# A change to a kernel

A Trainium2 kernel in raw Bass. Each change is traced through the code before it is run; then its result is given, and at the end why.

## The inputs

From the reference program:

~~~python
D_MODEL = 1024
BATCH = 1
SEQ = 256
DEPTH = 2
HEAD_DIM = 64
HEADS_A = 8
HEADS_B = 8
HEADS_C = 8
WIDTH = HEADS_A * HEAD_DIM
N_BRANCH = 3
ROPE_DIM = HEAD_DIM // 4
ROPE_THETA = 500000.0
MOBA_BLOCK = 256
MOBA_TOPK = 3
MOBA_Q_CHUNK = 32
IDX_HEADS = 8
IDX_DIM = 64
DSA_TOPK_MAX = 256
Q_BLOCK = 128
RMS_EPS = 1e-6
SECTION_SIZES = (
    WIDTH, WIDTH, WIDTH, WIDTH,
    WIDTH, WIDTH, WIDTH, WIDTH,
    WIDTH, WIDTH, WIDTH, WIDTH,
    IDX_HEADS * IDX_DIM, IDX_DIM, IDX_HEADS,
    HEADS_C,
    N_BRANCH * D_MODEL,
)
D_IN = sum(SECTION_SIZES)
SPLIT_POINTS = tuple(int(v) for v in np.cumsum(SECTION_SIZES)[:-1])
CTX_LEN = 256
GRID_W = 64
D_FF = 2816
N_MOD = 9
EPS = 1e-6
ROPE_BASE = 10000.0
MLA_HEADS = 8
MLA_NOPE = 64
MLA_ROPE = 32
MLA_V = 64
MLA_Q_LORA = 384
MLA_KV_LORA = 256
CONV_CH = 512
CONV_WIDTH = 31
GQA_HEADS = 8
GQA_KV_HEADS = 2
NA_HEADS = 8
WIN_H = 8
WIN_W = 16
EVEN_KV_COLS = MLA_KV_LORA + MLA_ROPE
EVEN_CONV_OFF = EVEN_KV_COLS + MLA_Q_LORA
def setup_inputs(seed=0):
    out = dict(first_inputs(seed))
    for name, value in second_inputs(seed + 1).items():
        if name != "x":
            out[name + "_2"] = value
    return out
def setup_inputs(seed=0):
    import zlib
    import numpy as np
    out = dict(_drawn_inputs(seed))
    spreads = {}
    factors = {'norm_gain': 3.953,
     'l0_mod_b_2': 3.499,
     'l0_ffn1_norm_2': 8.0,
     'l0_mix_norm_2': 8.0,
     'l0_mla_q_norm_2': 8.0,
     'l0_mla_w_uq_2': 3.094,
     'l0_mla_kv_norm_2': 8.0,
     'l0_mla_q_gain_2': 8.0,
     'l0_mla_k_gain_2': 8.0,
     'l0_conv_glu_b_2': 28.393,
     'l0_conv_dw_b_2': 27.893,
     'l0_conv_ln_g_2': 36.499,
     'l0_conv_ln_b_2': 41.616,
     'l0_ffn2_norm_2': 8.0,
     'l1_mod_b_2': 4.111,
     'l1_ffn1_norm_2': 8.0,
     'l1_mix_norm_2': 8.0,
     'l1_gqa_q_gain_2': 8.0,
     'l1_gqa_k_gain_2': 21.458,
     'l1_na_q_gain_2': 8.0,
     'l1_na_k_gain_2': 23.554,
     'l1_na_rpb_2': 64.0,
     'l1_ffn2_norm_2': 32.73}
    for name, (base, spread) in spreads.items():
        noise = np.random.default_rng([zlib.crc32(name.encode()), seed]).standard_normal(out[name].shape)
        drawn = base * np.exp(spread * noise) if base else spread * noise
        out[name] = __import__('jax').numpy.asarray(drawn.astype(out[name].dtype))
    for name, factor in factors.items():
        out[name] = (out[name] * factor).astype(out[name].dtype)
    return out
~~~

## The kernel

This version passes the check below. Parts that the changes do not touch are left out, as marked.

~~~python
from contextlib import ExitStack, contextmanager
import numpy as np
import concourse.bass as bass
from concourse import mybir
from concourse.alu_op_type import AluOpType as ALU
ACT = mybir.ActivationFunctionType
F32 = mybir.dt.float32
F32R = mybir.dt.float32r
AX_X = mybir.AxisListType.X
P = 128
D = 1024
KD = D // P
SEQ = 256
CTX = 256
TOK = SEQ + CTX
# ... lines 16 to 22 left out
KH = KF // 2
KH_X = KD // 2
N_MOD = 9
MT = N_MOD * KD
TAPS = 31
PAD = TAPS // 2
YW = SEQ + 2 * PAD
# ... lines 30 to 37 left out
BANK = 512
PARTS = 4
LAG = 3
GROUPS = 4
GW = P // GROUPS
# ... lines 43 to 51 stand in the diff
MODS = {}
for place, n_mods in MOD_PLACES:
    done = sum(len(m) for m in MODS.values())
    MODS[place] = [divmod(c, MT // 2) for c in range(done, done + n_mods)]
assert sum(n for _, n in MOD_PLACES) == MT
BATCHES = {}
for place in MODS:
    BATCHES.setdefault("b2.0.heads" if place in ("b2.0.conv", "b2.0.uq") else place, []).extend(MODS[place])
# ... lines 60 to 84 left out
        for at, kind in ((1, "mean"), (2, "center"), (3, "square"), (4, "var"), (5, "root"), (6, "invert"), (7, "scale")):
# ... lines 86 to 89 left out
        for at, c in ((6, 0), (8, 1)):
# ... lines 91 to 95 left out
        for at, c in ((4, 0), (6, 1)):
            out[at].append(("split", 1, c))
    return out
def weight_plan():
    plan = []
    def mods(place):
        plan.extend((f"mod{l}", 1, KD * 256) for l, _ in MODS[place])
    def fill(nm):
        for kind, l, _ in sum(fillers(nm), []):
# ... lines 105 to 113 left out
    for l in range(2):
        for br in range(2):
            for part in "qkvg":
# ... lines 117 to 119 left out
                else:
                    plan.append((f"b1.{l}.{part}{br}", 2, KD * 256))
        plan += [(f"b1.{l}.qi", 2, KD * 256), (f"b1.{l}.misc", 1, KD * 144)]
        for part in "qkvg":
            plan.append((f"b1.{l}.{part}2", 2, KD * 256))
        fill(f"b1.{l}.att")
        plan += [(f"b1.{l}.branch", 6, KW * 512), (f"b1.{l}.out", 4, KD * 256)]
    for l in range(2):
        ffn(f"b2.{l}.ffn1", f"b2.{l}.n1")
# ... lines 129 to 135 stand in the diff
            plan += [("b2.0.ukv", 1, 2 * 1024)] + between[5:7]
            mods("b2.0.heads")
        else:
            plan += [("b2.1.in", 8, KD * 256)]
            mods("b2.1.heads")
            plan += [("b2.1.in", 1, KD * 256)]
        fill(f"b2.{l}.att")
        plan += [(f"b2.{l}.out", 4, KD * 256)]
# ... lines 144 to 150 left out
    at, out = 0, {}
# ... lines 152 to 161 left out
PARAM, N_PARAM = columns(
# ... lines 163 to 165 left out
    + [("q_norm", 3), ("kv_norm", 2), ("q_gain_n", 1), ("q_gain_r", 1), ("k_gain_n", 1), ("k_gain_r", 1),
       ("glu_b", 8), ("dw_w", 4 * TAPS), ("dw_b", 4), ("ln_g", 4), ("ln_b", 4),
       ("gq_gain", 1), ("gk_gain", 1), ("nq_gain", 1), ("nk_gain", 1), ("cond", 2 * KD)])
SEMAPHORES = (
# ... lines 170 to 176 stand in the diff
        self.labels, self.strides, self.turns, self.banks = {}, {}, {}, {}
class Engine:
    def __init__(self, book, sems):
        self.book, self.sems = book, sems
# ... lines 181 to 183 left out
    def step(self, sem, label=None):
        n = self.count[sem.name] = self.count.get(sem.name, 0) + 1
        self.last = (sem.name, n, self.loop_name)
        for name in (label, self.next_label):
            if name is not None:
                assert name not in self.book.labels, name
                self.book.labels[name] = self.last
        self.next_label = None
        if self.loop_name is None:
            return n
        return self.turn * self.stride(self.loop_name, sem.name) + n
    def name_last(self, label):
        self.book.labels[label] = self.last
    def name_next(self, label):
        self.next_label = label
    def stride(self, loop, sem):
        return self.book.before.strides[loop, sem] if self.book.before else 1
    def at(self, label, shift=0, it=None):
        sem, n, loop = self.book.before.labels[label]
        if loop is None:
            return self.sems[sem], n
        stride = self.stride(loop, sem)
        if it is None and loop == self.loop_name:
            return self.sems[sem], self.turn * stride + (n + shift * stride)
        return self.sems[sem], n + (self.book.before.turns[loop] - 1 if it is None else it) * stride
    def new(self, label, shift=0, it=None):
        if self.book.before is None:
            return False
        sem, n, loop = self.book.before.labels[label]
        if self.loop_name is not None:
            return loop == self.loop_name or self.seen.get(sem, 0) < n
        value = self.at(label, shift, it)[1]
        if self.seen.get(sem, 0) >= value:
            return False
        self.seen[sem] = value
        return True
    @contextmanager
    def loop(self, engine, name, turns, first=0):
        before = dict(self.count)
# ... lines 223 to 231 left out
    def bank(self, label):
        return self.book.before.banks[label] if self.book.before else 0
def program(nc, book, weights, d_const, d_param, d_x, d_ctx, d_bias, d_out):
    plan = weight_plan()
# ... lines 236 to 246 left out
    with ExitStack() as ctx:
        def sb(name, shape):
            return ctx.enter_context(nc.sbuf_tensor(name, shape, F32))
        SLAB = 31880
        slab_at = (nc.sbuf_base + 63) // 64 * 64
        slab = sb("slab", [P, SLAB])
# ... lines 253 to 272 left out
        csil = sb("csil", [P, KD, 2 * GW - 2])
        mods = sb("mods", [P, 2, MT, 2])
        mscale = sb("mscale", [P, KD, 2])
        warm = sb("warm", [P, 1])
        mod_rows = sb("mod_rows", [P, 256])
        AREAS = ((2 * KD * TOK, 2 * KD * TOK + 2 * KH * TOK), (2 * KD * TOK + 2 * KH * TOK + PARTS * KH * P, SLAB))
        psum = ctx.enter_context(nc.psum_tensor("psum", [P, BANKS, BANK], F32))
        sems = {n: ctx.enter_context(nc.semaphore(n)) for n in SEMAPHORES}
# ... lines 281 to 293 stand in the diff
            return cst[:, at:at + n]
        def R(name, i=0, n=None):
            at, m = PARAM[name]
            return prm[:, at + i:at + (m if n is None else i + n)]
        class Space:
            def __init__(self):
                self.at = [a for a, _ in AREAS]
            def take(self, *shape, area=0):
                n = int(np.prod(shape))
                v = slab[:, self.at[area]:self.at[area] + n]
                self.at[area] += n
                assert self.at[area] <= AREAS[area][1], (area, self.at)
                if len(shape) == 2:
                    v = v.rearrange("p (a b) -> p a b", a=shape[0])
                if len(shape) == 3:
                    v = v.rearrange("p (a b c) -> p a b c", a=shape[0], b=shape[1])
                return v
# ... lines 311 to 337 left out
            if j < 6:
                return more_gates[:, 2 * j - 8:2 * j - 6, :]
            return (qT[0], kT[0], qT[1])[(j - 6) // 2][:, 2 * (j % 2):2 * (j % 2) + 2, :]
        s2 = Space()
# ... lines 342 to 350 stand in the diff
        m_kr = s2.take(TOK)
        m_v = s2.take(4, WIDTH, area=1)
# ... lines 353 to 358 stand in the diff
        s3 = Space()
        g_ck = s3.take(TOK)
        g_cv = s3.take(4, P)
        g_nk = s3.take(4, TOK)
# ... lines 363 to 527 left out
        def _(sp):
            E = Engine(book, sems)
            sp.dma_start(prm[:, :], d_param).then_inc(s_first, 16)
            sp.dma_start(cst[:, 0:EARLY], d_const[:, 0:EARLY]).then_inc(s_first, 16)
            for i in range(2):
                sp.dma_start(x[:, KH_X * i:KH_X * i + KH_X, 0:SEQ], d_x[:, KH_X * i:KH_X * i + KH_X, :]).then_inc(s_x, 16)
            for c, s in enumerate(stage_of):
# ... lines 535 to 541 left out
                if k >= lead + SLOTS:
                    if k > lead + SLOTS:
                        continue
                    with E.loop(sp, s, turns, first=1) as it:
                        for u in range(SLOTS):
                            if E.new(f"w{first + lead + u}", shift=-1):
                                sp.wait_ge(*E.at(f"w{first + lead + u}", shift=-1))
# ... lines 549 to 552 left out
                if c >= SLOTS:
                    label, turn = used(c - SLOTS)
                    if E.new(label, it=turn):
                        sp.wait_ge(*E.at(label, it=turn))
                sp.dma_start(slot_of(c)[:, 0:w], weights[s][base, :, :]).then_inc(landed[c % SLOTS], 16)
                if s == "b1.0.k0" and k == 1:
# ... lines 559 to 564 stand in the diff
                    for r in range(4):
                        for hh in range(HEADS):
                            q, part = divmod(r, 2)
                            sp.dma_start(
                                g_bias[HD * part:HD * part + HD, 2 * hh + q, :].rearrange("c (j k) -> c j k", j=4),
                                d_bias[hh, 7 - r:11 - r, :, :].rearrange("j c k -> c j k")).then_inc(s_bias, 16)
            if E.new("last.h7"):
                sp.wait_ge(*E.at("last.h7"))
            sp.dma_start(d_out, x[:, :, 0:SEQ]).then_inc(s_out, 16)
            sp.wait_ge(s_out, 16)
        @block.tensor
        def _(pe):
            E = Engine(book, sems)
            state = dict(c=0, bank=0, o=0, rotating=BANKS, held=[])
            occupant = {}
            def take(label, rotating=None, fixed=None):
                rotating = rotating or state["rotating"]
                b = state["bank"] % rotating if fixed is None else fixed
                if fixed is None:
                    state["bank"] = (b + 1) % rotating
                if b in occupant:
                    if E.new(occupant[b] + "'"):
                        pe.wait_ge(*E.at(occupant[b] + "'"))
                occupant[b] = label
                book.banks[label] = b
                return psum[:, b, :]
            def next_chunk():
                c = state["c"]
                state["c"] += 1
                pe.wait_ge(landed[c % SLOTS], 16 * (c // SLOTS + 1))
                return c, slot_of(c)
            def product(out, lhsT, rhs, k, n):
                return nc.tensor.matmul(out, lhsT, rhs, start=(k == 0), stop=(k == n - 1))
            def features(nm, c, w, cols, rhs, N, tiles, first=0, rotating=None):
                per = BANK // N
                wv = w[:, 0:len(rhs) * cols].rearrange("p (k n) -> p k n", n=cols)
# ... lines 601 to 614 left out
            def features3(nm, c, rhs, N, tiles, first=0, rotating=None, close=True):
                per = BANK // N
                lo = mixer_lo(c)
                for t in range(tiles):
# ... lines 619 to 624 left out
                    for k, (r_hi, r_lo, ready) in enumerate(rhs):
                        if t == 0 and ready:
                            if E.new(ready):
                                pe.wait_ge(*E.at(ready))
# ... lines 629 to 635 left out
            def first_features(names, rhs, N):
                per = BANK // N
                accs, chunks = {}, {}
                for k, i in FIRST:
# ... lines 640 to 645 left out
                    r_hi, r_lo, ready = rhs[k]
# ... lines 647 to 693 left out
            def tokens(nm, c, w, cols, a, b, lhs, ntok, first=0, close=True):
                n = b - a
                per = BANK // n
                wv = w[:, 0:len(lhs) * cols].rearrange("p (k n) -> p k n", n=cols)
# ... lines 698 to 726 left out
            def norm(nm, summed_before=0):
# ... lines 728 to 744 left out
                mm.then_inc(summed, 1)
# ... lines 746 to 750 left out
            def context_sums(k):
# ... lines 752 to 758 left out
                mm.then_inc(summed, 1)
# ... lines 760 to 762 left out
            def joint_sums(some):
# ... lines 764 to 766 left out
                for k in some:
# ... lines 768 to 775 left out
                    mm.then_inc(summed, 1)
                    E.step(summed, f"joint.c{k}")
            def joint_norm(nm):
# ... lines 779 to 789 left out
                mm.then_inc(summed, 1)
# ... lines 791 to 796 left out
                for j in range(2):
                    row = C("ident")[0:2 * GW, GW * j:GW * j + 1].broadcast_to([2 * GW, P])
                    mm = product(acc[:, P * j:P * j + P], row, rs[0:2 * GW, P:2 * P], 0, 1)
                mm.then_inc(summed, 1)
                E.step(summed, "final.rs")
            def rotate(nm, view, mat, ready, N):
                acc = take(nm)
                if E.new(ready):
                    pe.wait_ge(*E.at(ready))
# ... lines 806 to 827 stand in the diff
                n = len(units)
                rotating = ROTATING - bool(MODS[nm])
                for t in range(n + 3):
                    if t < n:
                        u = units[t]
                        for ready in heads_ready(nm, u):
                            if E.new(ready):
                                pe.wait_ge(*E.at(ready))
# ... lines 836 to 856 left out
                    for kind, l, c in fill[t]:
# ... lines 858 to 861 left out
                        if kind == "merge":
                            chunk, w = next_chunk()
# ... lines 864 to 913 left out
            def conv_sums(what):
                acc = take(f"b2.0.conv.{what}", ROTATING - 1)
                for t in range(4):
                    ready = f"b2.0.conv.{'y' if what == 'mean' else 'sq'}{t}"
# ... lines 918 to 922 left out
            def conv_spread(what):
                acc = take(f"b2.0.conv.{what}", ROTATING - 1)
                ready = "b2.0.conv.mean'" if what == "center" else "b2.0.conv.root"
# ... lines 926 to 929 left out
            def modulation(l, m, bank=7):
                place, i = PLACE_OF[l, m]
                if place == "b2.0.heads" or place in UNITS:
                    bank = ROTATING - 1
                c, w = next_chunk()
                if E.new("cond"):
                    pe.wait_ge(*E.at("cond"))
                if i == 0:
                    state["rows"] = take(f"rows.{place}", fixed=bank)
                acc = state["rows"]
                wv = w[:, 0:KD * 256].rearrange("p (k n) -> p k n", n=256)
                per = KD // GROUPS
                for a in range(per):
                    for j in range(GROUPS):
                        k = per * j + a
                        mm = product(acc[GW * j:GW * j + GW, 0:256], csil[:, k, GW - 2 - 2 * i:2 * GW - 2 - 2 * i], wv[:, k, :],
                                     per * i + a, per * len(BATCHES[place]))
                E.name_next(f"w{c}")
                mm.then_inc(modulation_multiplied, 1)
                E.step(modulation_multiplied, f"modrow{l}.{m}")
                if i == len(BATCHES[place]) - 1:
                    E.name_last(f"rows.{place}")
# ... lines 952 to 959 left out
            def ffn(nm, nn, N, then=None):
# ... lines 961 to 996 left out
                for half in range(2):
# ... lines 998 to 1023 left out
                    for o in range(KD):
# ... lines 1025 to 1029 left out
                        ready = [3 * (tile + k + 1) for k in range(KH)] if o == 0 else None
# ... lines 1031 to 1059 left out
            def spread_pieces(nm, i):
                pieces, spreads, _, roots = head_norms(nm)
# ... lines 1062 to 1161 left out
            rhs = normed("b2.0.nm", TOK)
            state["rotating"] = 7
            for j in range(7):
                if j == 5:
# ... lines 1166 to 1173 stand in the diff
                if j > 1:
                    c, w = next_chunk()
                    features3("b2.0.in", c, rhs, TOK, 2, first=2 * j)
                if 1 <= j <= 3:
                    sum_piece("b2.0.lora", 2 * j - 2)
                    sum_piece("b2.0.lora", 2 * j - 1)
            def up_tile(label, view, wv, cols, rhs):
                acc = take(label)
                for k, (r, ready) in enumerate(rhs):
                    if E.new(ready):
                        pe.wait_ge(*E.at(ready))
# ... lines 1185 to 1187 left out
            mods_left = list(MODS["b2.0.uq"])
            q_low = [(m_cq[:, k, :], f"b2.0.lora.cq{k}.n") for k in range(3)]
            for t in range(6):
                if t % 3 == 0:
                    c, w = next_chunk()
                    wv = w[:, 0:3 * 384].rearrange("p (k n) -> p k n", n=384)
# ... lines 1194 to 1203 left out
            wv = w[:, 0:2048].rearrange("p (k n) -> p k n", n=1024)
# ... lines 1205 to 1213 left out
            mods_left = list(MODS["b2.0.heads"])
# ... lines 1215 to 1257 left out
            mods_left = list(MODS["b2.1.heads"])
# ... lines 1259 to 1280 left out
        def _(act):
            E = Engine(book, sems)
            A = nc.scalar.activation
            def bank(label, N=BANK):
                if E.new(label):
                    act.wait_ge(*E.at(label))
                return psum[:, E.bank(label), 0:N]
            def norm(nm, ahead=None):
# ... lines 1289 to 1302 left out
                A(rs[:, 0:N // GROUPS], sum_bank(nm, N // GROUPS), ACT.Sqrt, scale=1.0 / D,
                  bias=C("eps")).then_inc(rooted, 1)
# ... lines 1305 to 1317 left out
            def joint_norm(ahead):
# ... lines 1319 to 1335 left out
                A(rs[0:2 * GW, P:2 * P], psum[0:2 * GW, E.bank("joint.sum"), 0:P], ACT.Sqrt, scale=1.0 / D,
                  bias=C("eps")[0:2 * GW, :]).then_inc(rooted, 1)
# ... lines 1338 to 1355 left out
            def modulate(nm, l, which, N, ahead):
                if E.new(f"{nm}.mscale"):
                    act.wait_ge(*E.at(f"{nm}.mscale"))
                for k in range(KD):
                    if E.new(f"{nm}.t{k}"):
                        act.wait_ge(*E.at(f"{nm}.t{k}"))
                    for g in range(N // SEQ):
                        v = squares[:, k % 4, SEQ * g:SEQ * g + SEQ]
                        A(v, v, ACT.Identity, scale=mscale[:, k, g:g + 1],
                          bias=mods[:, l, 24 * which + k, g:g + 1]).then_inc(shifted, 1)
# ... lines 1366 to 1378 left out
            def attention(nm):
# ... lines 1380 to 1382 left out
                for t in range(n + 3):
# ... lines 1384 to 1386 left out
                    if t < n:
                        u = units[t]
                        G = len(u["blocks"])
                        for i in range(2):
# ... lines 1391 to 1393 left out
                            for g, (a, w) in enumerate(u["blocks"]):
                                at = G * i + g
                                A(probs[:, t % 3, BANK * i + a:BANK * i + a + w], src[:, a:a + w], ACT.Exp,
                                  bias=stat[:, t % 4, at:at + 1],
# ... lines 1398 to 1486 left out
            def root(nm):
                _, _, scale, roots = head_norms(nm)
# ... lines 1489 to 1512 left out
            for l in range(2):
# ... lines 1514 to 1557 left out
                A(fz[:, 3, :], fz[:, 2, :], ACT.Ln, bias=C("one")).then_inc(copied, 1)
# ... lines 1559 to 1577 left out
            projections = chunks_of["b2.0.in"]
# ... lines 1579 to 1589 left out
            for i, t in enumerate(CONV_ORDER):
                for half in range(2):
                    lab = f"b2.0.in.{6 + 2 * i + half}"
                    A((m_gate if half else m_ca)[:, t, :], bank(lab), ACT.Sigmoid if half else ACT.Identity,
                      bias=R("glu_b", 4 * half + t, 1)).then_inc(copied, 1)
                    act.wait_ge(copied, E.step(copied, lab + "'"))
                if i == 0:
# ... lines 1597 to 1606 stand in the diff
                act.wait_ge(copied, E.step(copied, lab + "'"))
                square_piece("b2.0.heads", t)
            for t in range(4):
                lab = f"b2.0.ukv.{t}"
                A(m_kn[:, t, :], bank(lab), ACT.Copy).then_inc(copied, 1)
# ... lines 1612 to 1639 left out
            projections = chunks_of["b2.1.in"]
# ... lines 1641 to 1683 left out
            ffn("b2.1.ffn2", SEQ, "b2.1.n2")
        @block.gpsimd
        def _(pool):
            E = Engine(book, sems)
# ... lines 1688 to 1696 stand in the diff
                src, wk = m_y[:, i, :, k:k + SEQ], R("dw_w", TAPS * i + k, 1)
                if k == 0:
                    nc.gpsimd.tensor_scalar(out, src, wk, R("dw_b", i, 1), ALU.mult, ALU.add).then_inc(pool_tap_added, 1)
                else:
                    nc.gpsimd.tensor_scalar(term, src, wk, 1.0, ALU.mult, ALU.mult).then_inc(pool_tap_added, 1)
                    pool.wait_ge(pool_tap_added, E.step(pool_tap_added))
                    nc.gpsimd.tensor_tensor(out, out, term, ALU.add).then_inc(pool_tap_added, 1)
# ... lines 1704 to 1717 stand in the diff
            V = nc.vector
            def bank(label, N=BANK):
                if E.new(label):
                    dve.wait_ge(*E.at(label))
                return psum[:, E.bank(label), 0:N]
            def norm(nm, gain=None, to=None, ahead=None):
# ... lines 1724 to 1729 left out
                V.reciprocal(rs[:, 0:N // GROUPS], rs[:, 0:N // GROUPS]).then_inc(normed, 1)
# ... lines 1731 to 1734 left out
            def joint_norm(nm, ahead):
# ... lines 1736 to 1740 left out
                V.tensor_copy(rs[0:2 * GW, 0:P], acc[0:2 * GW, P:2 * P]).then_inc(normed, 1)
                dve.wait_ge(normed, E.step(normed))
                V.scalar_tensor_tensor(out=rs[0:2 * GW, 0:P], in0=acc[0:2 * GW, 0:P], scalar=EPS, in1=rs[0:2 * GW, 0:P],
                                       op0=ALU.mult, op1=ALU.add).then_inc(normed, 1)
# ... lines 1745 to 1751 left out
                V.reciprocal(rs[0:2 * GW, P:2 * P], rs[0:2 * GW, P:2 * P]).then_inc(normed, 1)
# ... lines 1753 to 1759 left out
                for k in range(KD):
                    V.scalar_tensor_tensor(out=x[:, k, 0:SEQ], in0=x[:, k, 0:SEQ], scalar=R("final", k, 1), in1=scale,
                                           op0=ALU.mult, op1=ALU.mult).then_inc(normed, 1)
                    dve.wait_ge(normed, E.step(normed, "final.rs'" if k == KD - 1 else None))
            def scaled(nm, gain, to, ahead):
                N = NORM_N[nm]
                scale = psum[:, E.bank(f"{nm}.rs"), 0:N]
                for k in range(KD + 2):
# ... lines 1768 to 1775 left out
                    if k < KD:
                        if to == "joint":
                            V.scalar_tensor_tensor(out=squares[:, k % 4, 0:SEQ], in0=x[:, k, 0:SEQ], scalar=gain[:, k:k + 1],
                                                   in1=scale[:, 0:SEQ], op0=ALU.mult, op1=ALU.mult).then_inc(normed, 1)
# ... lines 1780 to 1797 left out
            def split_chunk(c):
                for i in range(2):
                    split_piece(c, i)
# ... lines 1801 to 1827 left out
            def attention(nm):
# ... lines 1829 to 1831 left out
                for t in range(n + 3):
                    if t < n:
                        u = units[t]
                        G, st = len(u["blocks"]), stat[:, t % 4, :]
                        for i, lane in enumerate(u["lanes"]):
# ... lines 1837 to 1845 left out
                            if u["kind"] == "fox":
                                for g, (a, w) in enumerate(u["blocks"]):
                                    V.scalar_tensor_tensor(out=S[:, a:a + w], in0=S[:, a:a + w],
                                                           scalar=cq[:, g, lane["head"]:lane["head"] + 1],
                                                           in1=C("causal")[:, a:a + w], op0=ALU.add, op1=ALU.add).then_inc(probs_ready, 1)
# ... lines 1851 to 1861 left out
                    if 1 <= t <= n:
# ... lines 1863 to 1869 left out
                        for i in range(2):
                            for g, (a, w) in enumerate(u["blocks"]):
                                pv, at = probs[:, v % 3, BANK * i + a:BANK * i + a + w], 8 + G * i + g
                                V.tensor_scalar(pv, pv, st[:, at:at + 1], None, ALU.mult).then_inc(probs_ready, 1)
# ... lines 1874 to 1881 left out
                    if t >= 3:
# ... lines 1883 to 1886 left out
                        if u["last"]:
                            o = bank(state["ol"], SEQ)
                            if u["gate"] is not None:
                                V.tensor_tensor(u["dst"], o, u["gate"], ALU.mult).then_inc(probs_ready, 1)
                            else:
                                hi, lo = u["dst"]
                                V.tensor_copy(hi, o).then_inc(probs_ready, 1)
                                dve.wait_ge(probs_ready, E.step(probs_ready))
                                V.tensor_tensor(lo, o, hi.bitcast(F32), ALU.subtract).then_inc(probs_ready, 1)
# ... lines 1896 to 1903 stand in the diff
                    V.tensor_scalar(out, src, wk, R("dw_b", i, 1), ALU.mult, ALU.add).then_inc(tap_added, 1)
                else:
                    V.scalar_tensor_tensor(out=out, in0=src, scalar=wk, in1=out, op0=ALU.mult, op1=ALU.add)\
                        .then_inc(tap_added, 1)
                dve.wait_ge(tap_added, E.step(tap_added, f"b2.0.conv.y{i}" if k == TAPS - 1 else None))
# ... lines 1909 to 1919 left out
            def ffn(nm, l, N, which, ahead=None):
                def hidden(half, i, turn=None):
# ... lines 1922 to 1936 left out
                    V.tensor_tensor(s_m, s_m, psum[:, q % BANKS, 0:N], ALU.mult).then_inc(hidden_written, 1)
# ... lines 1938 to 1941 left out
                def add(half, o):
                    q = piece_number(nm, half, 2 * KH + o)
                    dve.wait_ge(piece_multiplied, q + 1)
                    for g in range(N // SEQ):
                        xv = x[:, o, SEQ * g:SEQ * g + SEQ]
                        V.scalar_tensor_tensor(out=xv, in0=psum[:, q % BANKS, SEQ * g:SEQ * g + SEQ], scalar=mscale[:, o, g:g + 1],
                                               in1=xv, op0=ALU.mult, op1=ALU.add).then_inc(ffn_added, 1)
# ... lines 1949 to 2025 left out
            for l in range(2):
# ... lines 2027 to 2104 left out
                for a in (0, HD):
                    V.tensor_scalar(csT[a:a + 8, :], b[a:a + 8, 0:SEQ], -1.0, None, ALU.mult).then_inc(combined, 1)
# ... lines 2107 to 2111 left out
                for n in range(3):
                    for j in range(2):
                        for i in range(2):
# ... lines 2115 to 2121 left out
                            V.scalar_tensor_tensor(out=mg if n == 0 else gt, in0=gt, scalar=1.0, in1=b,
                                                   op0=ALU.add, op1=ALU.mult).then_inc(combined, 1)
# ... lines 2124 to 2127 left out
                for j in range(4):
                    lab = f"{nm}.out{j}.0"
                    xv = x[:, 2 * j:2 * j + 2, 0:SEQ]
                    V.scalar_tensor_tensor(out=xv, in0=bank(lab).rearrange("p (a b) -> p a b", a=2), scalar=0.5, in1=xv,
                                           op0=ALU.mult, op1=ALU.add).then_inc(combined, 1)
# ... lines 2133 to 2142 left out
            projections = chunks_of["b2.0.in"]
            if E.new("b2.0.ffn1_out.x7"):
                dve.wait_ge(*E.at("b2.0.ffn1_out.x7"))
            V.memset(m_y.rearrange("p a b c -> p (a b c)"), 0.0).then_inc(combined, 1)
            dve.wait_ge(combined, E.step(combined))
            def glu(t):
# ... lines 2149 to 2151 left out
                V.tensor_tensor(m_y[:, t, :, PAD:PAD + SEQ], m_ca[:, t, :].rearrange("p (g s) -> p g s", g=2),
                                m_gate[:, t, :].rearrange("p (g s) -> p g s", g=2), ALU.mult).then_inc(combined, 1)
                dve.wait_ge(combined, E.step(combined, f"b2.0.conv.glu{t}"))
            V.tensor_scalar(R("q_gain_n", 0, 2), R("q_gain_n", 0, 2), 96 ** -0.5, None, ALU.mult).then_inc(combined, 1)
            dve.wait_ge(combined, E.step(combined))
            for half in ("ln_g", "ln_b"):
                V.tensor_scalar(R(half), R(half), 0.5, None, ALU.mult).then_inc(combined, 1)
                dve.wait_ge(combined, E.step(combined))
            for n in (2, 3, 4):
                split_chunk(projections[n])
            glu(3)
            invert("b2.0.lora")
            for i in range(3):
# ... lines 2165 to 2179 stand in the diff
                if i == 3:
                    rope_pieces("b2.0.heads")
            attention("b2.0.att")
            def add_mixer(nm, l, groups, per, ahead=None):
                add_mod_bias(l, 20, 24)
                for i in range(KD):
# ... lines 2186 to 2195 left out
                    for g in range(groups):
                        xv = x[:, i, SEQ * g:SEQ * g + SEQ]
                        lab = f"{nm}.out.{i // per}'" if g == groups - 1 and i % per == per - 1 else None
                        V.scalar_tensor_tensor(out=xv, in0=b[:, off + SEQ * g:off + SEQ * g + SEQ],
                                               scalar=mods[:, l, 40 + i, g:g + 1], in1=xv,
                                               op0=ALU.mult, op1=ALU.add).then_inc(mixer_added, 1)
# ... lines 2202 to 2215 left out
            projections = chunks_of["b2.1.in"]
            for n in (2, 3, 4, 5):
                split_chunk(projections[n])
            for gain in ("nq_gain", "gq_gain"):
                V.tensor_scalar(R(gain), R(gain), HD ** -0.5, None, ALU.mult).then_inc(combined, 1)
                dve.wait_ge(combined, E.step(combined))
            dve.wait_ge(s_bias, 16 * 4 * HEADS)
            for i in range(2 * HEADS):
                q = i % 2
                V.tensor_tensor(g_bias[:, i, :], g_bias[:, i, :], C("window")[:, SEQ * q:SEQ * q + SEQ], ALU.add).then_inc(combined, 1)
# ... lines 2226 to 2291 left out
    return np.concatenate([out[n] for n in CONST], 1)
def lay_out(I):
    W = {}
    for l in range(2):
# ... lines 2296 to 2307 left out
        W[f"mod{l}"] = chunked(g("mod_w"), 256)
        for f in ("ffn1", "ffn2"):
            w2 = g(f + "_w_in").reshape(D, 2, KF, P).transpose(0, 2, 1, 3).reshape(D, 2 * D_FF)
            w2 = chunked(w2, 256)
            W[f"b2.{l}.{f}_first"], W[f"b2.{l}.{f}_in0"], W[f"b2.{l}.{f}_in1"] = w2[:1], w2[1:KH], w2[KH:]
            for half in range(2):
                W[f"b2.{l}.{f}_out{half}"] = chunked(g(f + "_w_out")[KH * P * half:KH * P * (half + 1)], P)
# ... lines 2315 to 2320 stand in the diff
    u = I["l0_mla_w_ukv_2"].reshape(256, HEADS, 2, HD).transpose(0, 2, 1, 3).reshape(256, 1024)
    W["b2.0.ukv"] = chunked(u, 1024)
    W["b2.0.out"] = chunked(I["l0_w_out_2"], 256)
    w = I["l1_w_in_2"]
    pairs = [j for i in range(4) for j in (i, i + 4)]
    cq = w[:, 1280:1792].reshape(D, HEADS, HD)[:, pairs].reshape(D, WIDTH)
    W["b2.1.in"] = chunked(np.concatenate([w[:, 0:128], w[:, 256:768], w[:, 128:256], cq, w[:, 1792:], w[:, 768:1280]], 1), 256)
# ... lines 2328 to 2351 left out
    for n, (_, w_) in PARAM.items():
        assert prm[n].shape == (P, w_), (n, prm[n].shape)
    wide = np.pad(I["l1_na_rpb_2"], ((0, 0), (0, 0), (48, 48)))
    bias = np.stack([wide[:, :, 63 - c:127 - c] for c in range(64)], 2)
    small = dict(consts=constants(), params=np.concatenate([prm[n] for n in PARAM], 1),
                 x=I["x"][0].T.reshape(KD, P, SEQ).transpose(1, 0, 2), ctx=I["ctx_2"][0].T.reshape(KD, P, CTX).transpose(1, 0, 2),
                 bias=bias)
# ... lines 2359 to 2364 left out
def kernel(**inputs):
    import concourse.bacc as bacc
    from concourse.bass_utils import run_bass_kernel_spmd
    W, arrays = lay_out({n: np.asarray(v) for n, v in inputs.items()})
# ... lines 2369 to 2371 left out
    for _ in range(2):
# ... lines 2373 to 2378 left out
~~~

## The check

Each version is built for the chip and then run in the instruction-level simulator with its race detector on. The run must end, and the outputs must be finite and agree with the reference within bounds. A version can fail by a data race, a semaphore race, a deadlock, NaN or inf, wrong values, a read of memory that it has not written, or a refusal by the build. The simulator fills memory that was never written with NaN and refuses most reads of bytes that still belong to an earlier tile.

## Change 1, to the kernel above

~~~diff
--- before.py
+++ after.py
@@ -43,9 +43,10 @@
 PIECES = 2 * KH + KD
 UNITS = {"b1.0.att": 12, "b1.1.att": 12, "b2.0.att": 12, "b2.1.att": 16}
 CAUSAL = P + SEQ
-DVE_CONV, POOL_CONV = 2, 1
-PE_CONV = DVE_CONV + POOL_CONV
 CONV_ORDER = (3, 0, 2, 1)
+PE_CONV, POOL_CONV, DVE_CONV = CONV_ORDER[0:2], CONV_ORDER[2], CONV_ORDER[3]
+QUADS = (TAPS + 3) // 4
+REACH = SEQ + 4 * (QUADS - 1)
 MOD_PLACES = [("b1.0.att", 12), ("b1.1", 2), ("b1.1.att", 9), ("b2.0.n1", 2), ("b2.0.nm", 3), ("b2.0.conv", 3), ("b2.0.uq", 7),
               ("b2.0.heads", 6), ("b2.0.att", 7), ("b2.0.n2", 2), ("b2.1.n1", 3), ("b2.1.nm", 3), ("b2.1.heads", 6), ("b2.1.att", 5),
               ("b2.1.n2", 2)]
@@ -129,7 +130,8 @@
         mods(f"b2.{l}.nm")
         if l == 0:
             plan += [("b2.0.in", 5, KD * 256)]
-            mods("b2.0.conv")
+            taps = [(f"mod{m}", 1, KD * 256) for m, _ in MODS["b2.0.conv"]]
+            plan += taps[0:1] + [("b2.0.taps", 1, len(PE_CONV) * QUADS * P)] + taps[1:]
             plan += [("b2.0.in", 2, KD * 256)]
             between = [("mod%d" % m, 1, KD * 256) for m, _ in MODS["b2.0.uq"]]
             plan += [("b2.0.uq", 1, 3 * 384)] + between[0:2] + [("b2.0.uq", 1, 3 * 384)] + between[2:5]
@@ -170,7 +172,7 @@
     "attended", "combined", "copied", "exponentiated", "piece_multiplied", "gated",
     "hidden_written", "weights_rounded", "weights_split", "ffn_added", "mixer_added", "modulation_copied", "modulation_multiplied", "modulation_turned", "multiplied", "normed",
     "partnered", "probs_ready", "projected", "rooted", "roped", "scales_prepared",
-    "shifted", "squared", "summed", "tap_added", "tap_multiplied", "pool_tap_added", "diagonal_built", "cleared")
+    "shifted", "squared", "summed", "tap_added", "tap_multiplied", "pool_tap_added", "cleared")
 class Book:
     def __init__(self, before=None):
         self.before = before
@@ -281,13 +283,14 @@
         (attended, combined, copied, exponentiated, piece_multiplied, gated,
          hidden_written, weights_rounded, weights_split, ffn_added, mixer_added, modulation_copied, modulation_multiplied, modulation_turned, multiplied, normed,
          partnered, probs_ready, projected, rooted, roped, scales_prepared,
-         shifted, squared, summed, tap_added, tap_multiplied, pool_tap_added, diagonal_built, cleared) = sems.values()
+         shifted, squared, summed, tap_added, tap_multiplied, pool_tap_added, cleared) = sems.values()
         landed = [ctx.enter_context(nc.semaphore(f"weights_landed{i}")) for i in range(SLOTS)]
         s_first = ctx.enter_context(nc.semaphore("first_constants_landed"))
         s_const = ctx.enter_context(nc.semaphore("constants_landed"))
         s_x = ctx.enter_context(nc.semaphore("x_landed"))
         s_ctx = ctx.enter_context(nc.semaphore("context_landed"))
         s_bias = ctx.enter_context(nc.semaphore("bias_landed"))
+        s_shift = ctx.enter_context(nc.semaphore("shifted_copies_landed"))
         s_out = ctx.enter_context(nc.semaphore("output_written"))
         def C(name):
             at, n = CONST[name]
@@ -342,9 +345,10 @@
         low_at = s2.at[0]
         m_ckv = s2.take(2, TOK)
         m_cq = s2.take(3, TOK)
-        m_diag = s2.take(4, P)
-        y_at = s2.at[0]
+        y_at = s2.at[0] + 4 * P
+        s2.at[0] = y_at
         m_y = s2.take(4, 2, YW)
+        shifted_at = s2.at[0]
         m_qn = s2.take(4, TOK)
         m_qr = s2.take(2, TOK)
         m_kn = s2.take(4, TOK)
@@ -353,6 +357,10 @@
         m_ca = s2.take(4, TOK, area=1)
         m_roots = s2.take(4, P, area=1)
         m_yc = m_ca
+        copies = GROUPS * 2 * REACH
+        m_shifted = [slab[:, shifted_at + copies * n:shifted_at + copies * (n + 1)].rearrange("p (g a w) -> p g a w", g=GROUPS, a=2)
+                     for n in range(len(PE_CONV))]
+        assert 2 * copies <= 10 * TOK
         m_gate = m_v
         probs2 = slab[:, low_at:low_at + 6 * BANK].rearrange("p (a b) -> p a b", a=3)
         probsT2 = slab[:, y_at:y_at + 4 * BANK].rearrange("p (a b) -> p a b", a=2)
@@ -559,6 +567,16 @@
                     sp.dma_start(cst[:, EARLY:N_CONST], d_const[:, EARLY:N_CONST]).then_inc(s_const, 16)
                 if s == "b1.0.q1" and k == 1:
                     sp.dma_start(x[:, :, SEQ:TOK], d_ctx).then_inc(s_ctx, 16)
+                for n in range(len(PE_CONV)):
+                    if s == f"mod{MODS['b2.0.conv'][0][0]}" and c == start["b2.0.taps"][0] + 1 + n:
+                        for ready in ("b2.0.conv.margin", f"b2.0.conv.glu{PE_CONV[n]}"):
+                            if E.new(ready):
+                                sp.wait_ge(*E.at(ready))
+                        for j in range(4):
+                            w = min(REACH, YW - j)
+                            for g in range(GROUPS):
+                                sp.dma_start(m_shifted[n][GW * j:GW * j + GW, g, :, 0:w],
+                                             m_y[GW * g:GW * g + GW, PE_CONV[n], :, j:j + w]).then_inc(s_shift, 16)
                 if s == "b2.1.in" and k == 4:
                     if E.new("b2.1.ffn1_out.x7"):
                         sp.wait_ge(*E.at("b2.1.ffn1_out.x7"))
@@ -806,22 +824,17 @@
                 rows = view.shape[0]
                 product(acc[0:rows, 0:N], C(mat)[0:rows, 0:rows], view, 0, 1).then_inc(partnered, 1)
                 E.step(partnered, nm)
-            def convolve(mods_left):
-                mods_left = list(mods_left)
-                i = PE_CONV
-                acc = take("b2.0.conv.pe", fixed=6)
-                if E.new(f"b2.0.conv.glu{i}"):
-                    pe.wait_ge(*E.at(f"b2.0.conv.glu{i}"))
-                for k in range(TAPS):
-                    if E.new(f"b2.0.conv.diag{k}"):
-                        pe.wait_ge(*E.at(f"b2.0.conv.diag{k}"))
-                    product(acc.rearrange("p (g s) -> p g s", g=2), m_diag[:, k % 4, :], m_y[:, i, :, k:k + SEQ], k, TAPS)\
-                        .then_inc(tap_multiplied, 1)
-                    E.step(tap_multiplied, f"b2.0.conv.tap{k}")
-                    if k == TAPS - 1:
-                        E.name_last("b2.0.conv.pe")
-                    if k % 10 == 3:
-                        modulation(*mods_left.pop(0))
+            def convolve(n, wv, chunk=None):
+                acc = take(f"b2.0.conv.pe{n}", fixed=6).rearrange("p (a s) -> p a s", a=2)
+                pe.wait_ge(s_shift, 16 * 4 * GROUPS * (n + 1))
+                for k in range(QUADS):
+                    for g in range(GROUPS):
+                        mm = product(acc[GW * g:GW * g + GW, :, :], wv[:, n, k, GW * g:GW * g + GW], m_shifted[n][:, g, :, 4 * k:4 * k + SEQ],
+                                     k, QUADS)
+                if chunk is not None:
+                    E.name_next(f"w{chunk}")
+                mm.then_inc(tap_multiplied, 1)
+                E.step(tap_multiplied, f"b2.0.conv.pe{n}")
             def attention(nm):
                 units, fill = ATT[nm], fillers(nm)
                 probs, probsT = PROBS[nm]
@@ -1166,8 +1179,14 @@
                     state["rotating"] = 5
                     for i in range(3):
                         spread_pieces("b2.0.lora", i)
-                    convolve(MODS["b2.0.conv"])
+                    modulation(*MODS["b2.0.conv"][0])
+                    taps, w = next_chunk()
+                    wv = w[:, 0:len(PE_CONV) * QUADS * P].rearrange("p (n k c) -> p n k c", n=len(PE_CONV), k=QUADS)
+                    convolve(0, wv)
+                    for m in MODS["b2.0.conv"][1:]:
+                        modulation(*m)
                     rotate_pieces("b2.0.lora")
+                    convolve(1, wv, taps)
                 if j == 0:
                     first_features([f"b2.0.in.{i}" for i in range(4)], rhs, TOK)
                     turn("b2.0.nm", (state["bank"] + 3) % BANKS)
@@ -1597,10 +1616,11 @@
                     root("b2.0.lora")
                 if i == 1:
                     round_chunk(projections[5])
+                    for n, tile in enumerate(PE_CONV):
+                        A(m_yc[:, tile, :], bank(f"b2.0.conv.pe{n}"), ACT.Identity, bias=R("dw_b", tile, 1)).then_inc(copied, 1)
+                        act.wait_ge(copied, E.step(copied, f"b2.0.conv.pe{n}'"))
+                        E.name_last(f"b2.0.conv.y{tile}")
                     round_chunk(projections[6])
-                    A(m_yc[:, PE_CONV, :], bank("b2.0.conv.pe"), ACT.Identity, bias=R("dw_b", PE_CONV, 1)).then_inc(copied, 1)
-                    act.wait_ge(copied, E.step(copied, "b2.0.conv.pe'"))
-                    E.name_last(f"b2.0.conv.y{PE_CONV}")
             for t in range(6):
                 lab = f"b2.0.uq.{t}"
                 A(m_qn[:, t, :] if t < 4 else m_qr[:, t - 4, :], bank(lab), ACT.Copy).then_inc(copied, 1)
@@ -1688,9 +1708,8 @@
             nc.gpsimd.memset(csil[:, :, :].rearrange("p a b -> p (a b)"), 0.0).then_inc(cleared, 1)
             E.step(cleared, "cond.zero")
             pool.wait_ge(s_first, 32)
-            def tap(n):
-                i, k = divmod(n, TAPS)
-                i += DVE_CONV
+            def tap(k):
+                i = POOL_CONV
                 if E.new(f"b2.0.conv.glu{i}"):
                     pool.wait_ge(*E.at(f"b2.0.conv.glu{i}"))
                 out, term = (v.rearrange("p (g s) -> p g s", g=2) for v in (m_yc[:, i, :], rs[:, :]))
@@ -1704,14 +1723,11 @@
                 pool.wait_ge(pool_tap_added, E.step(pool_tap_added, f"b2.0.conv.y{i}" if k == TAPS - 1 else None))
             if E.new("b2.0.ffn1_out.x7"):
                 pool.wait_ge(*E.at("b2.0.ffn1_out.x7"))
-            for n in range(TAPS):
-                if n >= 4 and E.new(f"b2.0.conv.tap{n - 4}"):
-                    pool.wait_ge(*E.at(f"b2.0.conv.tap{n - 4}"))
-                nc.gpsimd.tensor_scalar(m_diag[:, n % 4, :], C("ident"), R("dw_w", PE_CONV * TAPS + n, 1), 1.0,
-                                        ALU.mult, ALU.mult).then_inc(diagonal_built, 1)
-                E.step(diagonal_built, f"b2.0.conv.diag{n}")
-            for n in range(POOL_CONV * TAPS):
-                tap(n)
+            for n in range(len(PE_CONV)):
+                nc.gpsimd.memset(m_shifted[n][3 * GW:P, :, :, REACH - 1:REACH], 0.0).then_inc(cleared, 1)
+                E.step(cleared, "b2.0.conv.margin" if n else None)
+            for k in range(TAPS):
+                tap(k)
         @block.vector
         def _(dve):
             E = Engine(book, sems)
@@ -1896,8 +1912,8 @@
                             dve.wait_ge(probs_ready, E.step(probs_ready, state["ol"] + "'"))
                             E.name_last(f"{nm}.o{v}")
             state = {}
-            def tap(n):
-                i, k = divmod(n, TAPS)
+            def tap(k):
+                i = DVE_CONV
                 out = m_yc[:, i, :].rearrange("p (g s) -> p g s", g=2)
                 src, wk = m_y[:, i, :, k:k + SEQ], R("dw_w", TAPS * i + k, 1)
                 if k == 0:
@@ -2165,15 +2181,12 @@
                 scale_pieces("b2.0.lora", i)
             glu(0)
             split_chunk(projections[5])
-            for k in range(TAPS):
-                tap(k)
-                if k == 19:
-                    split_chunk(projections[6])
             rope_pieces("b2.0.lora")
+            split_chunk(projections[6])
             glu(2)
             glu(1)
             for k in range(TAPS):
-                tap(TAPS + k)
+                tap(k)
             invert("b2.0.heads")
             for i in range(len(head_norms("b2.0.heads")[1])):
                 scale_pieces("b2.0.heads", i)
@@ -2315,6 +2328,12 @@
     w = I["l0_w_in_2"]
     conv = [w[:, 672 + 512 * half + P * t:672 + 512 * half + P * t + P] for t in CONV_ORDER for half in range(2)]
     W["b2.0.in"] = chunked(np.concatenate([w[:, :256]] + [w[:, 256:288]] * 4 + [w[:, 288:672]] + conv, 1), 256)
+    w = np.pad(I["l0_conv_dw_w_2"], ((0, 4 * QUADS - TAPS), (0, 0))).reshape(QUADS, 4, 4, GROUPS, GW)
+    taps = np.zeros((len(PE_CONV), 4, GW, QUADS, GROUPS, GW), np.float32)
+    for n, tile in enumerate(PE_CONV):
+        for j in range(GW):
+            taps[n, :, j, :, :, j] = w[:, :, tile, :, j].transpose(1, 0, 2)
+    W["b2.0.taps"] = taps.reshape(len(PE_CONV), P, QUADS * P).transpose(1, 0, 2).reshape(1, P, len(PE_CONV) * QUADS * P)
     u = I["l0_mla_w_uq_2"].reshape(384, HEADS, 96)
     u = np.concatenate([u[:, :, 0:64].reshape(384, 512), u[:, [0, 2, 1, 3, 4, 6, 5, 7], 64:96].reshape(384, 256)], 1)
     W["b2.0.uq"] = chunked(u, 384)
~~~

### Trace

1. Hunks in order.
- Constants: PE_CONV=(3,0), POOL_CONV=2, DVE_CONV=1, QUADS=8, REACH=284.
- Plan: chunk "b2.0.taps" enters after the first conv modulation chunk.
- Semaphores: "diagonal_built" goes, `s_shift` comes.
- Slab: m_diag's 512 columns become a gap; m_shifted[0..1] overlay m_qn, m_qr, m_kn.
- SP: 16 SBUF-to-SBUF copies per PE tile.
- PE: `convolve` rewritten in bank 6, called twice at j==5.
- ACT: evacuates pe0 and pe1, and round_chunk(projections[6]) moves behind them.
- Pool: diagonals go, two margin memsets come; taps cover tile 2 only.
- DVE: taps cover tile 1; rope and split 6 move ahead of glu(2).
- Host: "b2.0.taps" laid out.

2. Plan against PE order. Plan: in0..in4, mod, taps, mod, mod, in5, in6. At j==5, PE takes modulation, `taps, w = next_chunk()`, two modulations, then features3 for in5, and in6 at j==6. The orders agree. The chunk is 2*8*128 = 2048 wide, as KD*256 is.

3. Arithmetic of the convolution. Partition 32j+c of m_shifted[n][:, g, a, s] holds y[32g+c, s+j]. At quad k the read starts at 4k, so tap 4k+j is seen. The host sets taps[n, j, c, k, g, c] = w[4k+j, tile, g, c]; both sides have shape (4,8,4) after the transpose. Tap 31 is the zero pad. Accumulation runs over 8 quads per 32-partition quadrant, with start at k=0 in each quadrant. The PSUM page of the Trainium skill says a first matmul clears bits only for the quadrants it writes, so the interleaved g groups do not disturb each other.

4. Are all columns read also written? The last read is 28+255 = 283. Copy widths are min(284, 286-j): 284, 284, 284, 283. Only j=3 lacks column 283, on partitions 96 to 127, which `memset(m_shifted[n][3*GW:P, :, :, REACH-1:REACH], 0.0)` fills. SP waits for "b2.0.conv.margin", which is stepped at the second memset. No NaN arises.

5. Does the overlay collide? copies = 4*2*284 = 2272, two make 4544, below the 5120 of m_qn, m_qr and m_kn, so m_kr behind them is untouched. Earlier contents are ffn1's; Pool waits for "b2.0.ffn1_out.x7" before its memset, and SP's copies follow the margin. Later writers are ACT's uq and ukv copies, which come after ACT has waited for conv.pe1, hence after PE's last read. m_yc aliases m_ca: ACT overwrites tiles 3 and 0 only after PE, which waits on copies that waited for the glu of that tile. Closed if `s_shift` orders what it claims.

6. Banks. Passing code held bank 6 open while `modulation` took bank ROTATING-1 within the same loop, so that bank is not 6. The pe1 take waits for "b2.0.conv.pe0'", which ACT steps. Rotating is 5, so banks 0 to 4 serve rotate_pieces. No conflict is visible.

7. Deadlock. Let T be the taps chunk. PE's convolve(1) needs pe0', which ACT gives after round_chunk(projections[5]), which needs chunk T+3. SLOTS is in a left-out line. With four slots, T+3 waits for T-1, the modulation before convolve(0), and T+4 waits for wT, which needs convolve(1); ACT's rounding of in6 and DVE's split of in6 now both come after what convolve(1) needs (pe0' and rope's predecessors). That order closes. Three slots would cycle, but nothing printed shows three. SP's glu3 and glu0 waits need only in.6 to in.9, invert and scale_pieces, whose spread_pieces PE issues before convolve(0). No cycle there.

8. The count on `s_shift`. SP, after chunk T+1: 4*4 copies for n=0, each `.then_inc(s_shift, 16)`, total 256. After chunk T+2, with a wait on glu0: 16 more for n=1, total 512. PE: `pe.wait_ge(s_shift, 16 * 4 * GROUPS * (n + 1))`, so 256 and then 512. Question: can n=1 increments stand in for missing n=0 increments at the 256 wait? Between the two groups SP waits for no `s_shift` value. Its only waits are slot reuse, which under four slots asks for in4, and glu0.

9. Does glu0 follow convolve(0)? DVE issues glu(3), invert, three scale_pieces, glu(0). These need spread_pieces, issued by PE before its first modulation, and ACT's in.8 and in.9 copies. Nothing there needs conv.pe0. So glu0 may finish while n=0 copies are in flight, and n=1 copies may start.

10. Does one queue order them? Each copy spans 32 partitions, hence up to 16 engines, each posting its own +1. The DMA page of the Trainium skill says completion is not FIFO per issuing engine and that two DMAs in flight on one semaphore can meet a wait early. Engines that run ahead into n=1 can bring the sum to 256 while a slow engine still owes an n=0 share. PE then reads m_shifted[0] not fully landed. The wait at 512 is a full total and is sound.

11. Doubt on step 10: s_x also takes two increments of 16 from one queue, and its waits are left out, so whether the checker accepts a partial total from one queue cannot be read here. The printed weight stream uses one semaphore per slot, which avoids this pattern.

12. Remaining places. Labels y3, y0 (ACT), y1 (DVE) and y2 (Pool) are each named once. Label wT is set by name_next before the step. No printed wait on diag or tap labels is left. `start["b2.0.taps"][0]` rests on a left-out definition. The copies' operands step partitions in dim 0 only.

13. Weighing. Values, space, margins, banks and slot order close on the printed lines. The one fault found is the wait at 256 on `s_shift`, which increments of the second copy group can meet; a detector that treats one queue as ordered would let it by. The forecast is a semaphore race, held with moderate confidence.

Verdict before the run: it fails with a semaphore race (chance of passing: 45 in 100).

### Result

The version failed with a semaphore race.

~~~text
SemaphoreRace: SP (I-440) increments semaphore 138:shifted_copies_landed from 256 to 272 and is not ordered after PE (I-7955)'s wait for it >= 256, which can be met by SP (I-421) (incremented it to 16), SP (I-422) (incremented it to 32), SP (I-423) (incremented it to 48), SP (I-424) (incremented it to 64), SP (I-425) (incremented it to 80), SP (I-426) (incremented it to 96), SP (I-427) (incremented it to 112), SP (I-428) (incremented it to 128), SP (I-429) (incremented it to 144), SP (I-430) (incremented it to 160), SP (I-431) (incremented it to 176), SP (I-432) (incremented it to 192), SP (I-433) (incremented it to 208), SP (I-434) (incremented it to 224), SP (I-435) (incremented it to 240), SP (I-436) (incremented it to 256) and also by SP (I-422) (incremented it to 32), SP (I-423) (incremented it to 48), SP (I-424) (incremented it to 64), SP (I-425) (incremented it to 80), SP (I-426) 
~~~

## Trying a fix

Steps 8 to 10 found it: I-421 to I-436 are the n=0 copies, 16 to 256; I-440 begins n=1, 256 to 272, and PE's I-7955 waits for 256. SP must wait for the first total before copying again; separate semaphores would need three edits.

~~~diff
--- before.py
+++ after.py
@@ -570,4 +570,6 @@
                 for n in range(len(PE_CONV)):
                     if s == f"mod{MODS['b2.0.conv'][0][0]}" and c == start["b2.0.taps"][0] + 1 + n:
+                        if n:
+                            sp.wait_ge(s_shift, 16 * 4 * GROUPS * n)
                         for ready in ("b2.0.conv.margin", f"b2.0.conv.glu{PE_CONV[n]}"):
                             if E.new(ready):
~~~

Every n=1 increment now follows all sixteen n=0 completions, so PE's wait for 256 can be met only by those; 512 stays the full total. SP waits only for copies it has already issued, so the wait adds no cycle. No space, semaphore or count changes. The remaining risk is a fault the first one hid, most likely where m_shifted overlays earlier contents in left-out lines. Chance of passing: 84 in 100.

The patched version passed the check.

The pass confirms that the shared count was the fault, and the check found no other one behind it; the patched version was not run on a chip. The wait cures it. "SP must wait" is too strong: a semaphore per copy group, like `landed[c % SLOTS]` for weights, would also separate the totals. The patch gives up overlap: SP holds the second group and the weight chunks behind it until the first group lands.

## Why change 1 failed

A wait for a count is safe when every increment it did not count is ordered after that wait, or after the increments it counted. The DMA page of the Trainium skill says completion is not FIFO per issuing engine, so program order on SP gives neither. Before the change PE read `m_y` in place behind a `glu` label, with no DMA count.

On a chip, PE could multiply parts of `m_shifted[0]` that have not landed.

The trace in hindsight. Steps 8 to 10 decided it: the subtotal, the missing `s_shift` wait between the groups, and the completion rule.

Step 7 is false in "need only in.6 to in.9, invert and scale_pieces": on DVE, `glu(3)` also stands behind `split_chunk` of `projections[2]`, `[3]` and `[4]`. Its conclusion, no cycle, holds in the patched version, which keeps that order. Step 1 is false in "rope and split 6 move ahead of glu(2)": both already stood ahead of `glu(2)`; the change drops the first tap loop and puts `rope_pieces` before `split_chunk(projections[6])`.

The result settles step 11's doubt: the checker does not accept a partial total merely because one queue issued the DMAs. Step 6's bank of `modulation` rested on an inference, since `PLACE_OF` and `ROTATING` are left out; step 7's four slots and step 12's `start` were also unseen. Step 13 is therefore false in saying that slot order closes "on the printed lines": it closes only if `SLOTS` is large enough.

To carry over. When a change issues two groups of DMAs on one semaphore and waits for the first group's subtotal, check that something holds the second group's issue until the first group's total has been waited for. Being issued from one queue is not enough.
